# A change to a kernel

A Trainium2 kernel in raw Bass. Each change is traced through the code before it is run; then its result is given, and at the end why.

## The inputs

From the reference program:

~~~python
D_MODEL = 1024
BATCH = 1
SEQ = 256
DEPTH = 1
N_MEM = 256
N_HEADS_A = 8
HEAD_DIM_A = 64
WIDTH_A = N_HEADS_A * HEAD_DIM_A
DILATED_PATTERNS = ((128, 1), (512, 4), (2048, 16))
N_HEADS_B = 8
QK_NOPE_DIM = 64
QK_ROPE_DIM = 32
V_DIM_B = 64
WIDTH_B = N_HEADS_B * V_DIM_B
Q_LORA_RANK = 256
KV_LORA_RANK = 128
ROPE_THETA = 10000.0
MIX_WIDTH = WIDTH_A + WIDTH_B
IN_PROJ_WIDTH = 3 * WIDTH_A + Q_LORA_RANK + KV_LORA_RANK + QK_ROPE_DIM
NUM_BUCKETS = 32
MAX_DISTANCE = 1024
N_HEADS_MEM = 4
HEAD_DIM_MEM = D_MODEL // N_HEADS_MEM
N_EXPERTS = 32
TOP_K = 4
D_EXPERT = D_MODEL
SWIGLU_LIMIT = 7.0
SWIGLU_ALPHA = 1.702
EXPERT_BLOCK = 256
Q_BLOCK = 128
EPS = 1e-6
NEG_INF = -1e30
kernel_name = "hybrid_dilated_mla_moe_encoder"
_drawn_inputs = setup_inputs
def setup_inputs(seed: int = 0) -> dict:
    key = jax.random.key(seed)
    ks = jax.random.split(key, 32)
    f32 = jnp.float32
    L = DEPTH
    def nrm(k, shape, scale):
        return jax.random.normal(k, shape, f32) * scale
    def gain(k, shape):
        return 1.0 + 0.05 * jax.random.normal(k, shape, f32)
    x = nrm(ks[0], (BATCH, SEQ, D_MODEL), 1.0)
    mem = nrm(ks[1], (BATCH, N_MEM, D_MODEL), 1.0)
    positions = (jnp.arange(SEQ, dtype=jnp.int32)[None, :]
                 + jax.random.randint(ks[2], (BATCH, 1), 0, 1024, dtype=jnp.int32))
    return {
        "x": x,
        "mem": mem,
        "positions": positions,
        "g_mix": gain(ks[3], (L, D_MODEL)),
        "w_in": nrm(ks[4], (L, D_MODEL, IN_PROJ_WIDTH), D_MODEL ** -0.5),
        "g_q_a": gain(ks[5], (L, Q_LORA_RANK)),
        "w_q_b": nrm(ks[6], (L, Q_LORA_RANK, N_HEADS_B * (QK_NOPE_DIM + QK_ROPE_DIM)), Q_LORA_RANK ** -0.5),
        "g_kv_a": gain(ks[7], (L, KV_LORA_RANK)),
        "w_kv_b": nrm(ks[8], (L, KV_LORA_RANK, N_HEADS_B * (QK_NOPE_DIM + V_DIM_B)), KV_LORA_RANK ** -0.5),
        "rel_bias": nrm(ks[9], (NUM_BUCKETS, N_HEADS_A), 0.5),
        "g_out_a": gain(ks[10], (L, WIDTH_A)),
        "g_out_b": gain(ks[11], (L, WIDTH_B)),
        "w_o": nrm(ks[12], (L, MIX_WIDTH, D_MODEL), MIX_WIDTH ** -0.5),
        "g_xattn": gain(ks[13], (L, D_MODEL)),
        "g_mem": gain(ks[14], (L, D_MODEL)),
        "w_mq": nrm(ks[15], (L, D_MODEL, D_MODEL), D_MODEL ** -0.5),
        "w_mkv": nrm(ks[16], (L, D_MODEL, 2 * D_MODEL), D_MODEL ** -0.5),
        "w_mo": nrm(ks[17], (L, D_MODEL, D_MODEL), D_MODEL ** -0.5),
        "g_moe": gain(ks[18], (L, D_MODEL)),
        "w_router": nrm(ks[19], (L, D_MODEL, N_EXPERTS), D_MODEL ** -0.5),
        "b_router": nrm(ks[20], (L, N_EXPERTS), 0.01),
        "w_gate_up": nrm(ks[21], (L, N_EXPERTS, D_MODEL, 2 * D_EXPERT), D_MODEL ** -0.5),
        "b_gate_up": nrm(ks[22], (L, N_EXPERTS, 2 * D_EXPERT), 0.02),
        "w_down": nrm(ks[23], (L, N_EXPERTS, D_EXPERT, D_MODEL), D_EXPERT ** -0.5),
        "b_down": nrm(ks[24], (L, N_EXPERTS, D_MODEL), 0.02),
        "g_final": gain(ks[25], (D_MODEL,)),
    }
def setup_inputs(seed=0):
    import zlib
    import numpy as np
    out = dict(_drawn_inputs(seed))
    spreads = {}
    factors = {'g_xattn': 3.959, 'g_mem': 2.746, 'b_gate_up': 6.829, 'b_down': 7.861, 'b_router': 3.597}
    for name, (base, spread) in spreads.items():
        noise = np.random.default_rng([zlib.crc32(name.encode()), seed]).standard_normal(out[name].shape)
        drawn = base * np.exp(spread * noise) if base else spread * noise
        out[name] = __import__('jax').numpy.asarray(drawn.astype(out[name].dtype))
    for name, factor in factors.items():
        out[name] = (out[name] * factor).astype(out[name].dtype)
    return out
~~~

## The kernel

This version passes the check below. Parts that the changes do not touch are left out, as marked.

~~~python
import concourse.bass as bass
from concourse import mybir
from contextlib import ExitStack
import numpy as np
P = 128
D = 1024
SEQ = 256
TT = SEQ // P
KC = D // P
HEADS, DH = 8, 64
WA = HEADS * DH
QL, KVL = 256, 128
ROPE, NOPE = 32, 64
DQB = NOPE + ROPE
ZW = 3 * WA + QL + KVL + ROPE
ZN = ZW // 4
MH, MDH = 4, 256
NB = 32
NE, TOPK = 32, 4
BLK = 64
NOVF = SEQ * TOPK // BLK
NITEM = NE + NOVF
ROWS = 2
SLOT = ROWS * 2048
NGU, NDN = KC // ROWS, KC // (2 * ROWS)
NCH = NGU + NDN
NSLOT = 12
LEAD = 2
PAIRED = range(7, 27)
QUARTERED = (NSLOT, NSLOT + NGU, NSLOT + NCH)
LAST_UP, LAST_DOWN = (NE - 1) * NCH + NGU - 1, NE * NCH - 1
EPS = 1e-6
NORMS = ("x", "mem", "z", "o", "h", "h2", "f")
MEANS = {"x": 1, "mem": 2, "z": 3, "o": 4, "h": 5, "h2": 6, "f": 8}
SCALES = {"x": 1, "z": 2, "h": 3, "h2": 4, "f": 6}
BIG = 4096.0
LIMIT, ALPHA = 7.0, 1.702
PATTERNS = ((128, 1), (512, 4), (2048, 16))
LARGE = (8, 15, 27, 50, 91, 166, 305, 559)
FROM = list(range(8)) + list(LARGE)
ORDER = list(range(15, 0, -1)) + [0] + list(range(17, 32))
STEPS = [-1e9] + [1 - FROM[b + 1] for b in range(14, 0, -1)] + [0] + [FROM[b - 16] for b in range(17, 32)]
C_ID = 0
C_UP = C_ID + P
C_IOTA = C_UP + P
C_EXP = C_IOTA + SEQ
C_STEP = C_EXP + NE
C_FREQ = C_STEP + 1
C_MOD = C_FREQ + ROPE // 2
C_ITEM = C_MOD + NE
C_END = C_ITEM + NITEM
G_MIX, G_X, G_MEM, G_MOE, G_OUT, G_QA, G_KVA = 0, 8, 16, 24, 32, 40, 42
G_END = 43
FRONT = 64
EXTRA = 512
# ... lines 56 to 71 left out
def encoder_kernel(nc, x, xT, mem, pos, pos_col, posk, consts, log_counts, w_in, w_q_b, w_kv_b, rel_cur, rel_prev, w_o,
# ... lines 73 to 76 left out
    ALU = mybir.AluOpType
    ACT = mybir.ActivationFunctionType
    X = mybir.AxisListType.X
    ctx = ExitStack()
    with ctx:
        def sb(name, cols, dt=f32):
            return ctx.enter_context(nc.sbuf_tensor(name, [P, cols], dt))
        ring = sb("ring", NSLOT * SLOT)
        h = sb("h", TT * D)[:, :].rearrange("p (t d) -> p t d", t=TT)
        work = sb("work", FRONT + 2048 + 2048 + EXTRA)
# ... lines 87 to 92 left out
        trig = sb("trig", 6 * 32)
        def region(r, lo, n):
            return ring[:, r * SLOT + lo:r * SLOT + lo + n]
        def col_area(lo, n):
            return work[:, FRONT + 0 + lo:FRONT + 0 + lo + n]
        def pair_area(lo, n):
            return region(11, lo, n)
        def turn_area(lo, n):
            return work[:, FRONT + 2048 + lo:FRONT + 2048 + lo + n]
        def extra_area(lo, n):
            return work[:, FRONT + 4096 + lo:FRONT + 4096 + lo + n]
        def prob_area(lo, n):
            return region(7, lo, n)
        def spl(ap, t):
            return ap.rearrange("p (t d) -> p t d", t=t)
        def slot(j):
            return region(j % NSLOT, 0, SLOT)
        def slot_pair(j):
            return region(j % NSLOT, 0, 2 * SLOT)
        def pair_first(j):
            return j // NCH in PAIRED and j % 2 == 0 and j % NSLOT < NSLOT - 1
        def pieces(j):
            return 4 if j in QUARTERED else 0 if pair_second(j) else 1
        def pair_second(j):
            return j % 2 == 1 and pair_first(j - 1)
        def loads_before(j):
            return sum(pieces(i) for i in range(j % NSLOT, j, NSLOT))
        def up_rows(j, k):
            return slot(j + k // ROWS)[:, k % ROWS * 2 * D:(k % ROWS + 1) * 2 * D]
        def down_rows(j, f):
            return slot(j + NGU + f // (2 * ROWS))[:, f % (2 * ROWS) * D:(f % (2 * ROWS) + 1) * D]
        def over(ap, shape):
            return ap.to_broadcast(shape)
        ident = cst[:, C_ID:C_ID + P]
        def win(k, lo=0, n=ZW):
            return region((8, 9, 0, 1)[k // 2], k % 2 * ZW + lo, n)
        z = spl(region(8, 0, TT * ZW), TT)
        bias = region(9, 0, TT * HEADS * SEQ).rearrange("p (t h k) -> p t h k", t=TT, h=HEADS)
        qb = spl(region(0, 0, TT * HEADS * DQB), TT)
        k96 = spl(region(0, 1536, TT * HEADS * DQB), TT)
        v_b = spl(region(0, 3072, TT * WA), TT)
        wmo = spl(ring[:, 8 * SLOT:8 * SLOT + KC * D], KC)
        def wmkv(k):
            return region((2, 3, 4, 5)[k // 2], k % 2 * 2 * D, 2 * D)
        wo = spl(ring[:, 2 * SLOT:2 * SLOT + KC * D], KC)
        wmq = spl(ring[:, 4 * SLOT:4 * SLOT + KC * D], KC)
        kT_flat = region(10, 0, KC * SEQ)
        kT_mem = spl(kT_flat, KC)
# ... lines 141 to 152 left out
        xgT = gate_s = col_area(0, 512)
        hT = sig_s = col_area(512, 512)
        o_s = col_area(1024, 512)
        xg_s = col_area(1536, 512)
# ... lines 157 to 163 left out
        bdn = turn_area(0, D)[96:96 + NE, :]
        g_row = region(NE * NCH % NSLOT, 0, D)
        spare = turn_area(0, TT * D)
        qT_a = spl(turn_area(0, 4 * SEQ), 4)
# ... lines 168 to 175 left out
        NL = 4
        NPAIR, NSET = HEADS, 3
# ... lines 178 to 188 left out
        quad = ctx.enter_context(nc.psum_tensor("quad", [P, 2048], f32))
        bank = [quad[:, 512 * i:512 * (i + 1)] for i in range(4)]
        y_banks = ctx.enter_context(nc.psum_tensor("y_banks", [P, 2048], f32))
        bank += [y_banks[:, 512 * i:512 * (i + 1)] for i in range(4)]
        score_banks = quad[:, :].rearrange("p (j g t k) -> p j g t k", j=2, g=2, t=TT)
        names = """
# ... lines 195 to 204 left out
            xg_copied xgT_mm mask_ready rank_mm gate_in gate_e gates_ready gtT_mm gtT_ready counts_ready
            chunks_used parts_used gathered xg_ready scattered hid_mm hid_ready out_copied gsel_mm gsel_ready
            pick_ready bsel_ready gtok_ready gate_ready sig_ready up_ready gu_ready hmid_ready bgu_ready
            y_done f_sq f_scaled fin_pool fin_ready
        """.split()
        S = {n: ctx.enter_context(nc.semaphore(n)) for n in names}
        ld_eighth = [ctx.enter_context(nc.semaphore(f"ld_eighth{k}")) for k in range(KC)]
        ld_mkv = [ctx.enter_context(nc.semaphore(f"ld_mkv{k}")) for k in range(KC)]
        ld_tail = {LAST_UP: ld_eighth[0:4], LAST_DOWN: ld_eighth[4:8]}
        ld_slot = [ctx.enter_context(nc.semaphore(f"ld_slot{i}")) for i in range(NSLOT)]
        def rt2(lo, n):
            return rt[:, lo:lo + TT * n].rearrange("p (t n) -> p t n", t=TT)
        lg = rt2(0, NE)
        small = turn_area(1988, 47)
# ... lines 219 to 232 left out
        first_i, last0_i, items_i = (kept[:, 288 + i:289 + i].bitcast(i32) for i in range(3))
        def st(lo, n):
            return stat[:, lo:lo + n]
        stats_of = {n: (st(16 * i, 4), st(16 * i + 4, 4), st(16 * i + 8, 4), st(16 * i + 12, 4))
                    for i, n in enumerate(NORMS)}
        nwt = st(112, 4)
        NU = 2 * HEADS * TT
# ... lines 240 to 248 left out
        WO_BANKS = (0, 1, 2, 3, 6, 4, 5, 7)
        def sums_through(c):
            return c + 1 - (c // 4 + 1)
        block = ctx.enter_context(nc.Block())
        @block.sync
        def _(sp):
# ... lines 255 to 271 left out
            for k in range(KC):
                sp.dma_start(wmkv(k), w_mkv[k * P:(k + 1) * P, :]).then_inc(ld_mkv[k], 16)
                if k == 1:
                    sp.dma_start(wqb, w_q_b.rearrange("(c p) n -> p c n", p=P)).then_inc(S["ld_lora"], 16)
                    sp.dma_start(wkvb, w_kv_b).then_inc(S["ld_lora"], 16)
            wgu = w_gate_up.rearrange("e c p n -> c p e n")
            wdn = w_down.rearrange("e c p n -> c p e n")
            def load_chunk(j):
                e, c = divmod(j, NCH)
                src = wgu[c // 2, :, e, :] if c < NGU else wdn[0, :, e, :]
                sp.dma_start(slot(j), src[:, c % 2 * SLOT:(c % 2 + 1) * SLOT]).then_inc(ld_slot[j % NSLOT], 16)
            def load_quarter(j, q, landed):
                e, c = divmod(j, NCH)
                src = wgu[c // 2, :, e, :] if c < NGU else wdn[0, :, e, :]
                lo = c % 2 * SLOT + q * D
                sp.dma_start(slot(j)[:, q * D:(q + 1) * D], src[:, lo:lo + D]).then_inc(landed, 16)
            sp.wait_ge(S["bias_mm"], 32)
            load_chunk(1)
# ... lines 290 to 303 left out
            sp.dma_start(bdn, b_down).then_inc(S["ld_late"], 16)
            load_chunk(4)
            load_chunk(5)
            sp.wait_ge(S["sm_mm"], MH * TT)
            sp.wait_ge(S["bgu_ready"], 1)
            load_chunk(6)
            sp.wait_ge(S["om_mm"], MH)
            load_chunk(7)
            load_chunk(10)
            sp.wait_ge(S["wm_mm"], 4)
            load_chunk(8)
            sp.wait_ge(S["wm_mm"], 5)
            load_chunk(9)
            sp.wait_ge(S["rt_mm"], 2)
            sp.wait_ge(S["h2_sq"], 4)
            load_chunk(11)
            def last_of(e):
                return sp.value_load(last_i[0:1, e:e + 1], min_val=0, max_val=NITEM - 1)
            def refill_in_quarters(j, lasts):
                e, c = divmod(j - NSLOT, NCH)
                for q in range(4):
                    if q < 3:
                        sp.wait_ge(S["parts_used"], lasts[e] * 6 + (3 * (c // NGU) + q + 1))
                    else:
                        slot_free(j, lasts)
                    load_quarter(j, q, ld_slot[j % NSLOT])
            def slot_free(j, lasts):
                e, c = divmod(j - NSLOT, NCH)
                sp.wait_ge(S["chunks_used"], lasts[e] * NCH + (c + 1))
            sp.wait_ge(S["counts_ready"], 1)
            lasts = {0: sp.value_load(last0_i[0:1, :], min_val=0, max_val=NITEM - 1)}
            for e in range(LEAD, NE):
                if e == LEAD + 1:
                    sp.wait_ge(S["ends_ready"], 1)
                if e > LEAD:
                    lasts = {e - LEAD: last_of(e - LEAD)}
                for j in range(e * NCH, (e + 1) * NCH):
                    if pair_first(j):
                        slot_free(j + 1, lasts)
                        src = wgu[j % NCH // 2, :, e, :] if j % NCH < NGU else wdn[0, :, e, :]
                        sp.dma_start(slot_pair(j), src).then_inc(ld_slot[j % NSLOT], 16)
                    elif j in QUARTERED:
                        refill_in_quarters(j, lasts)
                    elif j in ld_tail:
                        slot_free(j, lasts)
                        for q in range(4):
                            load_quarter(j, q, ld_tail[j][q])
                    elif not pair_second(j):
                        slot_free(j, lasts)
                        load_chunk(j)
            slot_free(NE * NCH, {NE - LEAD: last_of(NE - LEAD)})
            sp.dma_start(g_row, g_final.rearrange("(a n) -> a n", a=1).to_broadcast([P, D])).then_inc(S["ld_wr"], 16)
            for i, (t, n) in enumerate(((1, 0), (0, 1), (1, 1), (0, 0))):
                if (t, n) == (0, 1):
                    sp.wait_ge(S["fin_pool"], 1)
                else:
                    sp.wait_ge(S["fin_ready"], (1, None, 2, 3)[i])
                sp.dma_start(out[t * P:(t + 1) * P, n * 512:(n + 1) * 512], h[:, t, n * 512:(n + 1) * 512]).then_inc(S["st_out"], 16)
            sp.wait_ge(S["st_out"], 16 * 4)
        @block.scalar
        def _(act):
# ... lines 365 to 371 left out
            def root(of, n):
                ms, y0 = stats_of[of][1][:, 0:n], stats_of[of][2][:, 0:n]
                act.wait_ge(S["ms_ready"], MEANS[of])
                act.activation(y0, ms, ACT.Sqrt).then_inc(S["root_ready"], 1)
            def fetch_table(i, func):
                act.activation(stat[:, 212 + i:213 + i], stats_of["x"][3][:, 0:1], func)
# ... lines 378 to 390 left out
            for i in range(0, 8, 2):
                act.wait_ge(S["z_mm"], i + 1)
                act.activation(z[:, i // 4, (i % 4) * ZN:(i % 4 + 1) * ZN], bank[i][:, 0:ZN], ACT.Copy,
                               scale=stats_of["x"][3][:, i // 4:i // 4 + 1]).then_inc(S["z_act"], 1)
            act.wait_ge(S["z_act"], 4)
# ... lines 396 to 402 left out
            def mem_keys(j, b):
                act.wait_ge(S["kT_mm"], j + 1)
                act.activation(kT_mem[:, 2 * j:2 * j + 2, :], spl(bank[b][:, :], 2), ACT.Copy).then_inc(S["kT_ready"], 1)
            def mem_values_out(j, b):
                act.wait_ge(S["v_mm"], j + 1)
                t, n = divmod(j, 2)
                act.activation(v_mem[:, t, n * 512:(n + 1) * 512], bank[b][:, :], ACT.Copy).then_inc(S["v_ready"], 1)
            mem_keys(0, 6)
            mem_keys(1, 7)
            act.wait_ge(S["rs_ready"], SCALES["z"])
            for j in range(4):
                act.wait_ge(S["qb_mm"], j + 1)
                t, n = divmod(j, 2)
                act.activation(qb[:, t, n * 384:(n + 1) * 384], bank[j][:, 0:384], ACT.Copy,
                               scale=stats_of["z"][3][:, t:t + 1]).then_inc(S["qb_ready"], 1)
            for j in range(2):
                act.wait_ge(S["aT_mm"], j + 1)
                act.activation(qT_a[:, 2 * j:2 * j + 2, :], spl(bank[j][:, :], 2), ACT.Copy,
                               scale=-DH ** -0.5).then_inc(S["qTa_ready"], 1)
            mem_keys(2, 4)
# ... lines 423 to 425 left out
            for j in range(4):
                act.wait_ge(S["q96_mm"], j + 1)
                act.activation(qT96[0:DQB, 2 * j:2 * j + 2, :], spl(bank[j][0:DQB, :], 2), ACT.Copy,
                               scale=DQB ** -0.5).then_inc(S["q96_ready"], 1)
            for j in range(4):
                act.wait_ge(S["k96_mm"], j + 1)
                act.activation(kT96[0:DQB, 2 * j:2 * j + 2, :], spl(bank[4 + j][0:DQB, :], 2), ACT.Copy).then_inc(S["k96_ready"], 1)
            def exponentials(c):
                act.wait_ge(S["s_read"], c + 1)
                if c >= 4:
                    act.wait_ge(S["pT_mm"], c - 2)
                for g in range(2):
                    for t in range(TT):
                        u = 4 * c + 2 * g + t
                        src = score[c % NSET][:, g, t, :] if c < 4 else score_banks[:, c % 2, g, t, :]
                        ins = act.activation(score[c % NSET][:, g, t, :], src, ACT.Exp, bias=nmax[:, u:u + 1],
                                             scale=-1.0 if c < 4 else 1.0, accum_out=den[:, u:u + 1])
                ins.then_inc(S["e_ready"], 1)
            def transposed(c):
                act.wait_ge(S["pT_mm"], c + 1)
                if c >= 2:
                    act.wait_ge(S["pv_mm"], c - 1)
                act.activation(probT[:, c % 2, 0, :, :], spl(bank[4][:, :], 2), ACT.Copy).then_inc(S["pT_act"], 1)
            def pair_out(c):
                act.wait_ge(S["pv_mm"], c + 1)
                o = bank[6][:, 0:SEQ]
                act.activation(oT[:, c, :], o, ACT.Copy, scale=gain[:, G_OUT + c:G_OUT + c + 1]).then_inc(S["oT_ready"], 1)
                dst = square_s[:, c % 2, :] if c % 4 else square_sum[:, c // 4, :]
                if c >= 2 and (c - 2) % 4:
                    act.wait_ge(S["oss_pool"], sums_through(c - 2))
                act.activation(dst, o, ACT.Square).then_inc(S["osq_ready"], 1)
# ... lines 457 to 473 left out
            for j in range(4):
                act.wait_ge(S["qm_mm"], j + 1)
                act.activation(qT_m[:, 2 * j:2 * j + 2, :], spl(bank[4 + j][:, :], 2), ACT.Copy,
                               scale=MDH ** -0.5).then_inc(S["qm_ready"], 1)
            def mem_transposed(v):
                act.wait_ge(S["pmT_mm"], v + 1)
                if v >= 2:
                    act.wait_ge(S["om_mm"], v - 1)
                act.activation(probT_m[:, v % 2, :, :], spl(bank[2 + v % 2][:, :], 2), ACT.Copy).then_inc(S["pmT_ready"], 1)
            def mem_out(v):
                act.wait_ge(S["om_mm"], v + 1)
                act.activation(oT_m[:, 2 * v:2 * v + 2, :], spl(bank[4 + v % 2][:, :], 2), ACT.Copy).then_inc(S["om_ready"], 1)
            act.wait_ge(S["rs_ready"], SCALES["h"])
            for u in range(MH * TT):
# ... lines 488 to 490 left out
                act.activation(prob_m[:, u % NL, :], bank[(0, 1, 6, 7)[u % 4]][:, 0:SEQ], ACT.Exp, bias=nm8[:, u:u + 1],
                               scale=stats_of["h"][3][:, u % TT:u % TT + 1],
                               accum_out=dn8[:, u:u + 1]).then_inc(S["em_ready"], 1)
                if u % TT == 1 and u >= 3:
                    mem_transposed(u // TT - 1)
                if u == 7:
# ... lines 497 to 501 left out
            def half_squared(t, n):
                act.wait_ge(S["h2_ready"], 2 * t + n + 1)
                act.activation(square_late[n], h[:, t, n * 512:(n + 1) * 512], ACT.Square, scale=D ** -0.5,
                               accum_out=stats_of["h2"][0][:, 2 * t + n:2 * t + n + 1]).then_inc(S["h2_sq"], 1)
            def token_root(t):
                act.wait_ge(S["ms_ready"], MEANS["h2"] + t)
                act.activation(stats_of["h2"][2][:, t:t + 1], stats_of["h2"][1][:, t:t + 1], ACT.Sqrt).then_inc(S["root_ready"], 1)
# ... lines 509 to 511 left out
                token_root(t)
            def gathered_copy(w):
                act.wait_ge(S["gathered"], w + 1)
                act.activation(xg_s, bank[2][:, :], ACT.Copy).then_inc(S["xg_copied"], 1)
            act.wait_ge(S["gate_in"], 1)
            for t in range(TT):
                act.activation(eg[:, t, :], top[:, t, 0:TOPK], ACT.Exp, bias=nmax0[:, t:t + 1],
                               accum_out=esum[:, t:t + 1])
                act.activation(ex[:, t, :], lg[:, t, :], ACT.Exp, bias=nmax0[:, t:t + 1]).then_inc(S["gate_e"], 1)
            gathered_copy(0)
            act.wait_ge(S["gtT_mm"], 1)
            act.activation(gT, bank[2][0:NE, 0:SEQ], ACT.Copy).then_inc(S["gtT_ready"], 1)
            act.wait_ge(S["counts_ready"], 1)
            items = act.value_load(items_i[0:1, :], min_val=NE, max_val=NITEM - 1)
            with act.Fori(0, items) as w:
                act.wait_ge(S["gate_ready"], w + 1)
                act.activation(sig_s, gate_s, ACT.Sigmoid, scale=ALPHA).then_inc(S["sig_ready"], 1)
                gathered_copy(w + 1)
                act.wait_ge(S["hid_mm"], w + 1)
                act.activation(hT, bank[2][:, :], ACT.Copy).then_inc(S["hid_ready"], 1)
                act.wait_ge(S["chunks_used"], w * NCH + NCH)
                act.wait_ge(S["scattered"], w + 1)
                act.activation(o_s, bank[3][:, :], ACT.Copy).then_inc(S["out_copied"], 1)
                act.wait_ge(S["gsel_mm"], w + 1)
                act.activation(gsel, bank[2][:, 0:TT * P], ACT.Copy).then_inc(S["gsel_ready"], 1)
            fetch_table(4, ACT.Sqrt)
            ss, ms, y0, rs = stats_of["f"]
            act.wait_ge(S["y_done"], 1)
            act.activation(spare[:, 0:512], bank[4][:, :], ACT.Square, scale=D ** -0.5,
                           accum_out=ss[:, 0:1]).then_inc(S["f_sq"], 1)
            act.wait_ge(S["y_done"], 2)
            act.activation(col_area(0, D), y_banks[:, D:2 * D], ACT.Square, scale=D ** -0.5,
                           accum_out=ss[:, 2:3]).then_inc(S["f_sq"], 1)
            root("f", 2)
            act.wait_ge(S["rs_ready"], SCALES["f"])
            act.activation(h[:, 0, 512:D], bank[5][:, :], ACT.Copy, scale=rs[:, 0:1]).then_inc(S["f_scaled"], 1)
        @block.gpsimd
        def _(pool):
# ... lines 550 to 563 left out
        def _(dve):
            links = [0]
            def link(ins):
                links[0] += 1
                ins.then_inc(S["vec_chain"], 1)
                dve.wait_ge(S["vec_chain"], links[0])
            def mean_square(of, n, width):
                ss, ms = stats_of[of][0][:, 0:n], stats_of[of][1][:, 0:n]
                dve.tensor_scalar(ms, ss, 1.0 / width, EPS, ALU.mult, ALU.add).then_inc(S["ms_ready"], 1)
            def refine(of, n):
                ms, y0, rs = (a[:, 0:n] for a in stats_of[of][1:4])
                nw = nwt[:, 0:n]
                dve.wait_ge(S["root_ready"], MEANS[of])
                link(dve.reciprocal(y0, y0))
                link(dve.tensor_tensor(nw, ms, y0, ALU.mult))
                link(dve.tensor_tensor(nw, nw, y0, ALU.mult))
                link(dve.tensor_scalar(nw, nw, -0.5, 1.5, ALU.mult, ALU.add))
                link(dve.tensor_tensor(rs, nw, y0, ALU.mult))
                return rs
            def with_gain(dst, src, col, n, m):
                return dve.tensor_tensor(dst, src, over(gain[:, col:col + n].unsqueeze(2), [P, n, m]), ALU.mult)
            def gained(dst, mm, ready, col, banks, tiles=range(TT)):
                for i in [2 * t + b for t in tiles for b in range(2)]:
                    t, b = divmod(i, 2)
                    dve.wait_ge(mm, i + 1)
                    with_gain(dst[:, 4 * b:4 * b + 4, t * P:(t + 1) * P], spl(bank[banks[i]][:, :], 4),
                              col + 4 * b, 4, P).then_inc(ready, 1)
# ... lines 591 to 605 left out
            def bucket_steps(half_no):
                n = SEQ // 8
                keys = posk_f[:, half_no * n:(half_no + 1) * n]
                dve.scalar_tensor_tensor(steps[half_no], over(keys.unsqueeze(2), [P, n, SEQ]), cst[:, C_STEP:C_STEP + 1],
                                         over(posrow[:, :].unsqueeze(1), [P, n, SEQ]), ALU.subtract,
                                         ALU.is_ge).then_inc(S["steps_ready"], 1)
# ... lines 612 to 663 left out
            for j in range(4):
                t, n = divmod(j, 2)
                dve.wait_ge(S["kvb_mm"], j + 1)
                src = bank[4 + j][:, :].rearrange("p (h n) -> p h n", h=4)
                kd = k96[:, t, :].rearrange("p (h n) -> p h n", h=HEADS)
                vd = v_b[:, t, :].rearrange("p (h n) -> p h n", h=HEADS)
                r = rs[:, 2 + t:3 + t]
                dve.tensor_scalar(kd[:, 4 * n:4 * n + 4, 0:NOPE], src[:, :, 0:NOPE], r, None, ALU.mult)
                dve.tensor_scalar(vd[:, 4 * n:4 * n + 4, :], src[:, :, NOPE:NOPE + DH], r, None, ALU.mult).then_inc(S["kvb_ready"], 1)
            for j in range(2):
                dve.wait_ge(S["aT_mm"], 3 + j)
# ... lines 675 to 701 left out
            def bias_out(f):
                hf, t, c = f // 16, f // 8 % 2, f % 8
                dve.wait_ge(S["bias_mm"], f + 1)
                k0 = hf * P + c * 16
                dve.tensor_reduce(bias[:, t, :, k0:k0 + 16].rearrange("p h k -> p k h"),
                                  bank[f % 4][:, 0:384].rearrange("p (k h s) -> p k h s", k=16, s=3), X,
                                  ALU.add).then_inc(S["bias_ev"], 1)
            def add_counts(hf, t):
                dve.wait_ge(S["bias_ev"], 16 * hf + 8 * t + 8)
                part_of = bias[:, t, :, hf * P:(hf + 1) * P]
                lo = t * SEQ + hf * P
                dve.tensor_tensor(part_of, part_of, over(log_m[:, lo:lo + P].unsqueeze(1), [P, HEADS, P]),
                                  ALU.subtract).then_inc(S["counts_in"], 1)
# ... lines 715 to 725 left out
            def score_minima(c):
                dve.wait_ge(S["s_mm"], c + 1)
                if c >= NSET:
                    dve.wait_ge(S["pT_mm"], c - 2)
                for g in range(2):
                    for t in range(TT):
                        u = 4 * c + 2 * g + t
                        ins = dve.tensor_tensor_reduce(score[c % NSET][:, g, t, :], score_banks[:, c % 2, g, t, :],
                                                       bias[:, t, 2 * c + g, :], 1.0, 3.0e38, ALU.add, ALU.min,
                                                       nmax[:, u:u + 1])
                ins.then_inc(S["s_read"], 1)
            def score_maxima(c):
                dve.wait_ge(S["s_mm"], c + 1)
                dve.tensor_reduce(nmax[:, 4 * c:4 * c + 4], score_banks[:, c % 2, :, :, :].rearrange("p g t k -> p (g t) k"),
                                  X, ALU.max, negate=True).then_inc(S["s_read"], 1)
            def normalise(c):
                dve.wait_ge(S["e_ready"], c + 1)
                r4 = rden[:, 4 * c:4 * c + 4]
                link(dve.reciprocal(r4, den[:, 4 * c:4 * c + 4]))
                e4 = score[c % NSET].rearrange("p g t k -> p (g t) k")
                dve.tensor_tensor(e4, e4, over(r4.unsqueeze(2), [P, 4, SEQ]), ALU.mult).then_inc(S["p_ready"], 1)
            def transposed(c):
                dve.wait_ge(S["pT_mm"], c + 1)
                if c >= 2:
                    dve.wait_ge(S["pv_mm"], c - 1)
                dve.tensor_copy(probT[:, c % 2, 1, :, :], spl(bank[5][:, :], 2)).then_inc(S["pT_vec"], 1)
# ... lines 752 to 765 left out
            def mixed_gained(t, b):
                dve.wait_ge(S["hT_mm"], 2 * t + b + 1)
                with_gain(hT_s[:, 4 * b:4 * b + 4, t * P:(t + 1) * P], spl(bank[2 * t + b][:, :], 4),
                          G_X + 4 * b, 4, P).then_inc(S["hTs_ready"], 1)
# ... lines 770 to 787 left out
            def mem_normalise(u):
                dve.wait_ge(S["em_ready"], u + 1)
                link(dve.reciprocal(rd8[:, u:u + 1], dn8[:, u:u + 1]))
                dve.tensor_scalar(prob_m[:, u % NL, :], prob_m[:, u % NL, :], rd8[:, u:u + 1], None,
                                  ALU.mult).then_inc(S["pm_ready"], 1)
# ... lines 793 to 807 left out
            def residual(j):
                t, n = divmod(j, 2)
                dve.wait_ge(S["wm_mm"], j + 1 if j < 3 else 5)
                hs = h[:, t, n * 512:(n + 1) * 512]
                dve.tensor_tensor(hs, bank[(0, 1, 6, 7)[j]][:, :], hs, ALU.add).then_inc(S["h2_ready"], 1)
            def columns(t, b):
                dve.wait_ge(S["h3T_mm"], 2 * t + b + 1)
                with_gain(h3T[t][:, 4 * b:4 * b + 4, :], spl(bank[2 + 2 * t + b][:, :], 4),
                          G_MOE + 4 * b, 4, P).then_inc(S["h3T_ready"], 1)
            def token_rs(t):
                ss, ms, y0, rs = stats_of["h2"]
                nw = nwt[:, t:t + 1]
                dve.wait_ge(S["h2_sq"], 2 * t + 2)
                dve.scalar_tensor_tensor(ms[:, t:t + 1], ss[:, 2 * t:2 * t + 1], EPS, ss[:, 2 * t + 1:2 * t + 2], ALU.add,
                                         ALU.add).then_inc(S["ms_ready"], 1)
                dve.wait_ge(S["root_ready"], MEANS["h2"] + t)
                link(dve.reciprocal(y0[:, t:t + 1], y0[:, t:t + 1]))
                link(dve.scalar_tensor_tensor(nw, ms[:, t:t + 1], y0[:, t:t + 1], y0[:, t:t + 1], ALU.mult, ALU.mult))
                link(dve.tensor_scalar(nw, nw, -0.5, 1.5, ALU.mult, ALU.add))
                dve.tensor_tensor(rs[:, t:t + 1], nw, y0[:, t:t + 1], ALU.mult).then_inc(S["rs_ready"], 1)
                dve.wait_ge(S["rs_ready"], SCALES["h2"] + t)
            def top_experts(t):
                dve.wait_ge(S["rt_mm"], t + 1)
                link(dve.scalar_tensor_tensor(lg[:, t, :], bank[t][:, 0:NE], stats_of["h2"][3][:, t:t + 1], brow, ALU.mult,
                                              ALU.add))
                link(dve.max(top[:, t, :], lg[:, t, :]))
                link(dve.max_index(topi[:, t, :], top[:, t, :], lg[:, t, :]))
                link(dve.tensor_tensor(oh[t], over(cst[:, C_EXP:C_EXP + NE].unsqueeze(1), [P, TOPK, NE]),
                                       over(topi[:, t, 0:TOPK].unsqueeze(2), [P, TOPK, NE]), ALU.is_equal))
                dve.tensor_reduce(mask_bf[:, t, :], oh[t].rearrange("p j e -> p e j"), X, ALU.max).then_inc(S["mask_ready"], 1)
                dve.wait_ge(S["mask_ready"], t + 1)
                link(dve.tensor_scalar(unset[:, t, :], mask_bf[:, t, :], BIG, -BIG, ALU.mult, ALU.add))
            def choose(e, off):
                for t in range(TT):
                    dve.tensor_scalar(pick[:, t, :], cst[:, bass.ds(off + C_IOTA, BLK)], place_e[:, t, bass.ds(e, 1)],
                                      stats_of["h2"][3][:, t:t + 1], ALU.is_equal, ALU.mult).then_inc(S["pick_ready"], 1)
            def choose_bias(e):
                dve.tensor_copy(bsel[0:96, :], over(cst[0:96, bass.ds(e + C_MOD, 1)], [96, BLK])).then_inc(S["bsel_ready"], 1)
            def gathered_out(w, parts=1):
                dve.wait_ge(S["xgT_mm"], w + 1)
                halves = gain[:, G_MOE:G_MOE + KC].rearrange("p (n c) -> p c n", n=2)
                m = 4 // parts
                for i in range(0, 4, m):
                    dve.tensor_tensor(xgT.rearrange("p (c n s) -> p c n s", c=4, n=2)[:, i:i + m, :, :],
                                      bank[3][:, :].rearrange("p (c n s) -> p c n s", c=4, n=2)[:, i:i + m, :, :],
                                      over(halves[:, i:i + m, :].unsqueeze(3), [P, m, 2, BLK]), ALU.mult).then_inc(S["xg_ready"], 1)
# ... lines 854 to 905 left out
            with dve.Fori(0, items) as w:
# ... lines 907 to 912 left out
                choose(e_nxt, off_nxt)
                dve.wait_ge(S["chunks_used"], w * NCH + 1)
                choose_bias(e_nxt)
                dve.wait_ge(S["chunks_used"], w * NCH + NGU)
                dve.tensor_scalar(gate_s, bank[0][:, :], LIMIT, None, ALU.min).then_inc(S["gate_ready"], 1)
                dve.tensor_scalar(up_s, bank[1][:, :], LIMIT, -LIMIT, ALU.min, ALU.max).then_inc(S["up_ready"], 1)
# ... lines 919 to 931 left out
            def out_scaled(t, n):
                dve.scalar_tensor_tensor(h[:, t, n * 512:(n + 1) * 512], bank[4 + 2 * t + n][:, :], rs[:, t:t + 1],
                                         g_row[:, n * 512:(n + 1) * 512], ALU.mult, ALU.mult).then_inc(S["fin_ready"], 1)
# ... lines 935 to 949 left out
        def _(pe):
            mm = pe.matmul
            def transposes(src, ready, per, done, banks, tiles=range(TT)):
                for t in tiles:
                    if ready:
                        pe.wait_ge(ready, per * (t + 1))
                    for b in range(2):
                        for j in range(4):
                            c = 4 * b + j
                            ins = pe.transpose(bank[banks[2 * t + b]][:, j * P:(j + 1) * P],
                                               src[:, t, c * P:(c + 1) * P], ident)
                        ins.then_inc(done, 1)
# ... lines 962 to 986 left out
            def mem_keys(c, b):
                for k in range(KC):
                    if c == 0:
                        pe.wait_ge(ld_mkv[k], 16)
                    ins = mm(bank[b][:, c % 2 * SEQ:(c % 2 + 1) * SEQ], wmkv(k)[:, c * P:(c + 1) * P], nT[:, k, :],
                             start=(k == 0), stop=(k == KC - 1))
                if c % 2:
                    ins.then_inc(S["kT_mm"], 1)
            def mem_values_in(t, banks):
                for n in range(2):
                    for k in range(KC):
                        ins = mm(bank[banks[n]][:, :], nT[:, k, t * P:(t + 1) * P], wmkv(k)[:, D + n * 512:D + (n + 1) * 512],
                                 start=(k == 0), stop=(k == KC - 1))
                    ins.then_inc(S["v_mm"], 1)
# ... lines 1001 to 1024 left out
            def bias_fill(f):
                hf, t, c = f // 16, f // 8 % 2, f % 8
                if f >= 4:
                    pe.wait_ge(S["bias_ev"], f - 3)
                for k in range(4):
                    ins = mm(bank[f % 4][:, 96 * k:96 * (k + 1)], steps[hf][:, 4 * c + k, t * P:(t + 1) * P], delta4[:, :],
                             start=True, stop=True)
                ins.then_inc(S["bias_mm"], 1)
# ... lines 1033 to 1087 left out
            def probs_transposed(c):
                pe.wait_ge(S["p_ready"], c + 1)
                if c >= 1:
                    pe.wait_ge(S["pT_act"], c)
                    pe.wait_ge(S["pT_vec"], c)
                for g in range(2):
                    for t in range(TT):
                        for m in range(TT):
                            ins = pe.transpose(bank[4 + g][:, m * SEQ + t * P:m * SEQ + (t + 1) * P],
                                               score[c % NSET][:, g, t, m * P:(m + 1) * P], ident)
                ins.then_inc(S["pT_mm"], 1)
# ... lines 1099 to 1111 left out
            def late_values(n, ks):
                if ks[0] == 0:
                    pe.wait_ge(S["v_ready"], n + 2)
                for k in ks:
                    ins = mm(bank[7][:, :], nT[:, k, P:2 * P], wmkv(k)[:, D + n * 512:D + (n + 1) * 512],
                             start=(k == 0), stop=(k == KC - 1))
                if ks[-1] == KC - 1:
                    ins.then_inc(S["v_mm"], 1)
            def mixed_out(j, ks=range(4)):
                t, g, n = j // 4, j // 2 % 2, j % 2
                for k in ks:
                    ins = mm(bank[WO_BANKS[j]][:, :], oT[:, 4 * g + k, t * P:(t + 1) * P],
                             wo[:, 4 * g + k, n * 512:(n + 1) * 512], start=(k == 0), stop=(k == 3))
                if ks[-1] == 3:
                    ins.then_inc(S["wo_mm"], 1)
            def mixed_columns(t, b):
                pe.wait_ge(S["h_ready"], 4 * t + 3 + b)
                for j in range(4):
                    c = 4 * b + j
                    ins = pe.transpose(bank[2 * t + b][:, j * P:(j + 1) * P], h[:, t, c * P:(c + 1) * P], ident)
                ins.then_inc(S["hT_mm"], 1)
            def mem_queries(c, ks):
                for k in ks:
                    ins = mm(bank[4 + c // 2][:, c % 2 * SEQ:(c % 2 + 1) * SEQ], wmq[:, k, c * P:(c + 1) * P], hT_s[:, k, :],
                             start=(k == 0), stop=(k == KC - 1))
                if c % 2 and ks[-1] == KC - 1:
                    ins.then_inc(S["qm_mm"], 1)
# ... lines 1139 to 1158 left out
            for j in range(2, 8):
# ... lines 1160 to 1167 left out
                if j == 7:
# ... lines 1169 to 1171 left out
                    mixed_out(j, range(2, 4))
                else:
                    mixed_out(j)
                if j == 5:
# ... lines 1176 to 1188 left out
            def mem_scores(u):
                hd, t = divmod(u, TT)
                if u < MH:
                    pe.wait_ge(S["qm_ready"], u + 1 if u >= 2 else hd + 1)
                if u in (2, 3):
                    pe.wait_ge(S["qm_ready"], 4)
# ... lines 1195 to 1201 left out
            def mem_probs(hd):
                pe.wait_ge(S["pm_ready"], 2 * hd + 2)
                if hd >= 2:
                    pe.wait_ge(S["pmT_ready"], hd - 1)
                for t in range(TT):
                    for m in range(TT):
                        ins = pe.transpose(bank[2 + hd % 2][:, m * SEQ + t * P:m * SEQ + (t + 1) * P],
                                           prob_m[:, (2 * hd + t) % NL, m * P:(m + 1) * P], ident)
                ins.then_inc(S["pmT_mm"], 1)
            def mem_values(hd):
                pe.wait_ge(S["pmT_ready"], hd + 1)
                if hd >= 2:
                    pe.wait_ge(S["om_ready"], hd - 1)
                for j in range(2):
                    for m in range(TT):
                        c = 2 * hd + j
                        ins = mm(bank[4 + hd % 2][:, j * SEQ:(j + 1) * SEQ], v_mem[:, m, c * P:(c + 1) * P],
                                 probT_m[:, hd % 2, m, :], start=(m == 0), stop=(m == TT - 1))
                ins.then_inc(S["om_mm"], 1)
# ... lines 1221 to 1232 left out
            def memory_out(j, ks):
                t, n = divmod(j, 2)
                for k in ks:
                    ins = mm(bank[(0, 1, 6, 7)[j]][:, :], oT_m[:, k, t * P:(t + 1) * P],
                             wmo[:, k, n * 512:(n + 1) * 512], start=(k == 0), stop=(k == KC - 1))
                return ins
            def columns(t, b):
                pe.wait_ge(S["h2_ready"], 2 * t + b + 1)
                for c in range(4 * b, 4 * b + 4):
                    ins = pe.transpose(bank[2 + 2 * t + b][:, c % 4 * P:(c % 4 + 1) * P], h[:, t, c * P:(c + 1) * P], ident)
                ins.then_inc(S["h3T_mm"], 1)
            def router(t, b):
                pe.wait_ge(S["h3T_ready"], 2 * t + b + 1)
                for k in range(4 * b, 4 * b + 4):
                    ins = mm(bank[t][:, 0:NE], h3T[t][:, k, :], wr[:, k, :], start=(k == 0), stop=(k == KC - 1))
                return ins
            def residual_in(t, n):
                pe.wait_ge(S["h2_ready"], 2 * t + n + 1)
                mm(bank[4 + 2 * t + n][:, :], ident, h[:, t, n * 512:(n + 1) * 512], start=True, stop=False,
                   skip_group_check=True)
# ... lines 1253 to 1276 left out
            def gather(first=False):
                for t in range(TT):
                    if first:
                        pe.wait_ge(S["pick_ready"], t + 1)
                    for n in range(2):
                        ins = mm(bank[2][n * BLK:(n + 1) * BLK, :], pick[:, t, :], h[:, t, n * 512:(n + 1) * 512],
                                 start=(t == 0), stop=(t == TT - 1))
                ins.then_inc(S["gathered"], 1)
            def gathered_columns(w):
                pe.wait_ge(S["xg_copied"], w + 1)
                for c in range(4):
                    ins = pe.transpose(bank[3][:, c * P:(c + 1) * P], xg_s[:, c * P:(c + 1) * P], ident)
                ins.then_inc(S["xgT_mm"], 1)
            def scatter(tiles=range(TT), last=False):
                for t in tiles:
                    for n in range(2):
                        lo = n * BLK
                        ins = mm(bank[4 + 2 * t + n][:, :], gsel[lo:lo + BLK, t * P:(t + 1) * P], o_s[lo:lo + BLK, :],
                                 start=False, stop=last, skip_group_check=True)
                return ins
            def biases(w):
                pe.wait_ge(S["bsel_ready"], w + 1)
                for n in range(4):
                    lo = n % 2 * BLK
                    mm(bank[n // 2][lo:lo + BLK, :], bsel[0:96, :], bgu[0:96, n * 512:(n + 1) * 512], start=True, stop=False)
            def chunk_in(j):
                if pair_second(j):
                    j -= 1
                if j not in ld_tail:
                    pe.wait_ge(ld_slot[j % NSLOT], 16 * (loads_before(j) + pieces(j)))
            def quarter_in(j, q):
                if j in ld_tail:
                    pe.wait_ge(ld_tail[j][q], 32)
            def item(w, j):
                pe.wait_ge(S["xg_ready"], w + 1)
                for k in range(KC):
                    if k == 2:
                        pe.wait_ge(S["xg_ready"], w + 2)
                    if k % ROWS == 0:
                        chunk_in(j + k // ROWS)
                    for n in range(4):
                        if n % 2 == 0:
                            quarter_in(j + k // ROWS, k % ROWS * 2 + n // 2)
                        lo = n % 2 * BLK
                        ins = mm(bank[n // 2][lo:lo + BLK, :], xgT[:, k % 4 * P + k // 4 * BLK:k % 4 * P + k // 4 * BLK + BLK],
                                 up_rows(j, k)[:, n * 512:(n + 1) * 512], start=False, stop=(k == KC - 1))
                        if j < LEAD * NCH and n % 2 and 2 * k + n // 2 < 3:
                            ins.then_inc(S["parts_used"], 1)
                    if k % ROWS == ROWS - 1:
                        ins.then_inc(S["chunks_used"], 1)
                pe.wait_ge(S["gsel_ready"], w + 1)
                pe.wait_ge(S["pick_ready"], w * TT + 2 * TT)
                gather()
                pe.wait_ge(S["out_copied"], w + 1)
                scatter().then_inc(S["scattered"], 1)
                gathered_columns(w + 1)
                pe.wait_ge(S["hmid_ready"], w + 1)
                for c in range(4):
                    ins = pe.transpose(bank[2][:, c * P:(c + 1) * P], h_s[:, c * P:(c + 1) * P], ident)
                ins.then_inc(S["hid_mm"], 1)
                biases(w + 1)
                pe.wait_ge(S["xg_ready"], w + 3)
                pe.wait_ge(S["hid_ready"], w + 1)
                for f in range(KC):
                    if f % (2 * ROWS) == 0:
                        chunk_in(j + NGU + f // (2 * ROWS))
                    quarter_in(j + NGU + f // (2 * ROWS), f % (2 * ROWS))
                    lhs = hT[:, f % 4 * P + f // 4 * BLK:f % 4 * P + f // 4 * BLK + BLK]
                    for n in range(2):
                        ins = mm(bank[3][n * BLK:(n + 1) * BLK, :], lhs,
                                 down_rows(j, f)[:, n * 512:(n + 1) * 512], start=(f == 0), stop=(f == KC - 1))
                    if j < LEAD * NCH and f < 2 * ROWS - 1:
                        ins.then_inc(S["parts_used"], 1)
                    if f % (2 * ROWS) == 2 * ROWS - 1:
                        ins.then_inc(S["chunks_used"], 1)
                pe.wait_ge(S["gtok_ready"], w + 1)
                for t in range(TT):
                    ins = pe.transpose(bank[2][:, t * P:(t + 1) * P], gtok[:, t, :, :].rearrange("p n s -> p (n s)"), ident)
                ins.then_inc(S["gsel_mm"], 1)
            def end_of(e):
                return pe.value_load(end_i[0:1, e:e + 1], min_val=1, max_val=NITEM - 1)
            residual_in(1, 1)
            gather(first=True)
            pe.wait_ge(S["counts_ready"], 1)
            first = pe.value_load(first_i[0:1, :], min_val=1, max_val=NITEM - 1)
            gathered_columns(0)
            pe.wait_ge(S["gates_ready"], 2)
            for t in range(TT):
                ins = pe.transpose(bank[2][0:NE, t * P:(t + 1) * P], gates_e[:, t, :], ident)
            ins.then_inc(S["gtT_mm"], 1)
            biases(0)
# ... lines 1368 to 1370 left out
            def down_biases():
                pe.wait_ge(S["gtT_ready"], 1)
                pe.wait_ge(S["ld_late"], 64)
                for t in range(TT):
                    for n in range(2):
                        ins = mm(bank[4 + 2 * t + n][:, :], gT[:, t * P:(t + 1) * P], bdn[:, n * 512:(n + 1) * 512],
                                 start=False, stop=False, skip_group_check=True)
            pe.wait_ge(S["ends_ready"], 1)
            for e in range(1, NE):
                if e == NE // 2:
                    down_biases()
                with pe.Fori(end_of(e - 1), end_of(e)) as w:
                    item(w, e * NCH)
            items = end_of(NE - 1)
            pe.wait_ge(S["out_copied"], items + 1)
# ... lines 1386 to 1388 left out
def kernel(x, mem, positions, g_mix, w_in, g_q_a, w_q_b, g_kv_a, w_kv_b, rel_bias, g_out_a, g_out_b, w_o,
# ... lines 1390 to 1393 left out
    def cols(g):
        return np.asarray(g).reshape(-1, P).T
    def by_partition(w, chunks):
        w = np.asarray(w)
        return w.reshape(NE, chunks, -1, P, w.shape[-1]).transpose(0, 1, 3, 2, 4).reshape(NE, chunks, P, -1)
    def by_column(a):
        return a.T.reshape(KC, P, SEQ).transpose(1, 0, 2).reshape(P, KC * SEQ)
# ... lines 1401 to 1407 left out
    ins = {
# ... lines 1409 to 1412 left out
        "rel_cur": np.tile(rel_cur, (P // NB, 1)), "rel_prev": np.tile(rel_prev, (P // NB, 1)),
        "w_o": w_o[0], "w_mq": w_mq[0], "w_mkv": w_mkv[0], "w_mo": w_mo[0],
        "w_router": w_router[0], "b_router": b_router[0], "w_gate_up": by_partition(w_gate_up[0], NGU // 2),
        "b_gate_up": b_gate_up[0], "w_down": by_partition(w_down[0], NDN // 2), "b_down": b_down[0], "g_final": g_final,
    }
    nc = bacc.Bacc("TRN2", target_bir_lowering=False, num_devices=1, dynamic_dma_scratch_size=1024)
    arrays, args = {}, []
    for name, a in ins.items():
        a = np.ascontiguousarray(a)
        arrays[f"in_{name}"] = a
        args.append(nc.dram_tensor(f"in_{name}", a.shape, mybir.dt.from_np(a.dtype), kind="ExternalInput").ap())
    args.append(nc.dram_tensor("out", (SEQ, D), mybir.dt.float32, kind="ExternalOutput").ap())
# ... lines 1425 to 1428 left out
~~~

## The check

Each version is built for the chip and then run in the instruction-level simulator with its race detector on. The run must end, and the outputs must be finite and agree with the reference within bounds. A version can fail by a data race, a semaphore race, a deadlock, NaN or inf, wrong values, a read of memory that it has not written, or a refusal by the build. The simulator fills memory that was never written with NaN and refuses most reads of bytes that still belong to an earlier tile.

## Change 1, to the kernel above

~~~diff
--- before.py
+++ after.py
@@ -27,7 +27,7 @@
 NSLOT = 12
 LEAD = 2
 PAIRED = range(7, 27)
-QUARTERED = (NSLOT, NSLOT + NGU, NSLOT + NCH)
+HALVED = (NSLOT, NSLOT + 1, NSLOT + 2)
 LAST_UP, LAST_DOWN = (NE - 1) * NCH + NGU - 1, NE * NCH - 1
 EPS = 1e-6
 NORMS = ("x", "mem", "z", "o", "h", "h2", "f")
@@ -112,7 +112,7 @@
         def pair_first(j):
             return j // NCH in PAIRED and j % 2 == 0 and j % NSLOT < NSLOT - 1
         def pieces(j):
-            return 4 if j in QUARTERED else 0 if pair_second(j) else 1
+            return 2 if j in HALVED else 0 if pair_second(j) else 1
         def pair_second(j):
             return j % 2 == 1 and pair_first(j - 1)
         def loads_before(j):
@@ -319,14 +319,16 @@
             load_chunk(11)
             def last_of(e):
                 return sp.value_load(last_i[0:1, e:e + 1], min_val=0, max_val=NITEM - 1)
-            def refill_in_quarters(j, lasts):
+            def refill_in_halves(j, lasts):
                 e, c = divmod(j - NSLOT, NCH)
-                for q in range(4):
-                    if q < 3:
-                        sp.wait_ge(S["parts_used"], lasts[e] * 6 + (3 * (c // NGU) + q + 1))
+                src = wgu[c // 2, :, e + LEAD, :]
+                for q in range(2):
+                    if q == 0:
+                        sp.wait_ge(S["parts_used"], lasts[e] * 3 + (c + 1))
                     else:
                         slot_free(j, lasts)
-                    load_quarter(j, q, ld_slot[j % NSLOT])
+                    lo = c % 2 * SLOT + q * 2 * D
+                    sp.dma_start(slot(j)[:, q * 2 * D:(q + 1) * 2 * D], src[:, lo:lo + 2 * D]).then_inc(ld_slot[j % NSLOT], 16)
             def slot_free(j, lasts):
                 e, c = divmod(j - NSLOT, NCH)
                 sp.wait_ge(S["chunks_used"], lasts[e] * NCH + (c + 1))
@@ -342,8 +344,8 @@
                         slot_free(j + 1, lasts)
                         src = wgu[j % NCH // 2, :, e, :] if j % NCH < NGU else wdn[0, :, e, :]
                         sp.dma_start(slot_pair(j), src).then_inc(ld_slot[j % NSLOT], 16)
-                    elif j in QUARTERED:
-                        refill_in_quarters(j, lasts)
+                    elif j in HALVED:
+                        refill_in_halves(j, lasts)
                     elif j in ld_tail:
                         slot_free(j, lasts)
                         for q in range(4):
@@ -527,8 +529,9 @@
                 act.wait_ge(S["gate_ready"], w + 1)
                 act.activation(sig_s, gate_s, ACT.Sigmoid, scale=ALPHA).then_inc(S["sig_ready"], 1)
                 gathered_copy(w + 1)
-                act.wait_ge(S["hid_mm"], w + 1)
-                act.activation(hT, bank[2][:, :], ACT.Copy).then_inc(S["hid_ready"], 1)
+                for i in range(2):
+                    act.wait_ge(S["hid_mm"], w * 2 + (i + 1))
+                    act.activation(hT[:, 256 * i:256 * (i + 1)], bank[2][:, 256 * i:256 * (i + 1)], ACT.Copy).then_inc(S["hid_ready"], 1)
                 act.wait_ge(S["chunks_used"], w * NCH + NCH)
                 act.wait_ge(S["scattered"], w + 1)
                 act.activation(o_s, bank[3][:, :], ACT.Copy).then_inc(S["out_copied"], 1)
@@ -1320,7 +1323,7 @@
                         lo = n % 2 * BLK
                         ins = mm(bank[n // 2][lo:lo + BLK, :], xgT[:, k % 4 * P + k // 4 * BLK:k % 4 * P + k // 4 * BLK + BLK],
                                  up_rows(j, k)[:, n * 512:(n + 1) * 512], start=False, stop=(k == KC - 1))
-                        if j < LEAD * NCH and n % 2 and 2 * k + n // 2 < 3:
+                        if j == 0 and k in (0, 2, 4) and n == 3:
                             ins.then_inc(S["parts_used"], 1)
                     if k % ROWS == ROWS - 1:
                         ins.then_inc(S["chunks_used"], 1)
@@ -1333,11 +1336,13 @@
                 pe.wait_ge(S["hmid_ready"], w + 1)
                 for c in range(4):
                     ins = pe.transpose(bank[2][:, c * P:(c + 1) * P], h_s[:, c * P:(c + 1) * P], ident)
-                ins.then_inc(S["hid_mm"], 1)
+                    if c % 2:
+                        ins.then_inc(S["hid_mm"], 1)
                 biases(w + 1)
                 pe.wait_ge(S["xg_ready"], w + 3)
-                pe.wait_ge(S["hid_ready"], w + 1)
                 for f in range(KC):
+                    if f in (0, 2):
+                        pe.wait_ge(S["hid_ready"], w * 2 + (f // 2 + 1))
                     if f % (2 * ROWS) == 0:
                         chunk_in(j + NGU + f // (2 * ROWS))
                     quarter_in(j + NGU + f // (2 * ROWS), f % (2 * ROWS))
@@ -1345,8 +1350,6 @@
                     for n in range(2):
                         ins = mm(bank[3][n * BLK:(n + 1) * BLK, :], lhs,
                                  down_rows(j, f)[:, n * 512:(n + 1) * 512], start=(f == 0), stop=(f == KC - 1))
-                    if j < LEAD * NCH and f < 2 * ROWS - 1:
-                        ins.then_inc(S["parts_used"], 1)
                     if f % (2 * ROWS) == 2 * ROWS - 1:
                         ins.then_inc(S["chunks_used"], 1)
                 pe.wait_ge(S["gtok_ready"], w + 1)
~~~

### Trace

1. Hunks in order.
 - Constants: `QUARTERED` (12, 16, 18) becomes `HALVED` (12, 13, 14).
 - `pieces`: 2 for those j.
 - sync: `refill_in_halves` writes ring slots 0, 1, 2 in two DMAs each. It waits on `parts_used` and `chunks_used`, and increments `ld_slot[0..2]`.
 - sync loop: calls the new routine.
 - scalar: `hT` is copied from `bank[2]` in two column halves, with two waits on `hid_mm` and two increments of `hid_ready` per item.
 - tensor up loop: `parts_used` is incremented only for j == 0, k in (0, 2, 4), n == 3.
 - tensor transposes: `hid_mm` is incremented after c = 1 and c = 3.
 - tensor down loop: the `hid_ready` wait is split over f = 0 and f = 2, and the `parts_used` increments are removed.

2. Do the halves hold the right weights? NGU = 4, NDN = 2, NCH = 6, SLOT = 4096, D = 1024. For j = 12, 13, 14, `divmod(j - NSLOT, NCH)` gives e = 0 and c = 0, 1, 2. `src = wgu[c // 2, :, e + LEAD, :]` then takes expert 2, pairs 0, 0, 1. `lo` is 0 and 2048 for c = 0, 4096 and 6144 for c = 1, 0 and 2048 for c = 2. Each DMA moves 2048 columns on both sides. `load_chunk(13)` would read columns 4096 to 8191 of pair 0, which are the same bytes. The source is right.

3. Is the first half free when `parts_used` reaches its target? Row k of chunk c = k // 2 sits at column k % 2 * 2048. Rows k = 0, 2, 4 are therefore the first halves of chunks 0, 1, 2. The n = 3 matmul is the last one reading such a row. It increments once, so each item of expert 0 adds 3, and item `lasts[0]` reaches `lasts[0] * 3 + (c + 1)` at chunk c. Example with last 0: values 1, 2, 3. With last 1: 4, 5, 6. The Trainium skill's TensorE page says matmuls start and complete in program order, so the n = 0, 1, 2 reads are finished too. The second half waits on `slot_free`, that is `chunks_used` ≥ `lasts[0] * 6 + c + 1`, incremented by the odd row. No overwrite follows. The expert-0 loop call is among the left-out lines after `biases(0)`; the other experts use `item(w, e * NCH)`, and j = 0 is what the count needs.

4. Does any wait still want the old `parts_used` counts? Chunks 16 and 18 now fall to `elif not pair_second(j): slot_free(j, lasts); load_chunk(j)`. For 16, e = 0 and c = 4, with `lasts` keyed 0. For 18, `lasts` is keyed 1 and `divmod(6, 6)` gives (1, 0). Experts 0 and 1 are read with existing keys. The removed down increments fed only the old routine among the printed lines.

5. Do the reads of the slots wait for enough? For j = 12, `loads_before` is pieces(0) = 1, so the wait is 16 * (1 + 2) = 48: one whole load and both halves. The same holds for 13 and 14. For j = 24 the count is 1 + 2 + 1 = 4, or 64. For j = 16 it is 16 * 2 = 32, one old and one new load. For j = 18, slot 6, it is also 32. Two halves may be in flight on one semaphore, but only the full 48 is waited for. The earlier wait on 16 by expert 0's items is passed before `parts_used` can release the first half.

6. Does the split of `hid_ready` cover each read of `hT`? The stationary operand is `hT[:, f % 4 * P + f // 4 * BLK ...]`. f = 0 starts at column 0, f = 1 at 128, f = 2 at 256, f = 3 at 384, f = 4 at 64, f = 7 at 448. f = 0 waits for 2w + 1, which covers columns 0 to 255; f = 2 waits for 2w + 2, which covers the rest. At w = 0 the values are 1 and 2; at w = 10 they are 21 and 22. `hid_mm` gains 2 per item and the scalar waits are 2w + 1 and 2w + 2, so the counts agree and nothing hangs. `hT` shares bytes with `sig_s`, whose use in forming the hidden values is in left-out VectorE lines; `hmid_ready` precedes the first transpose.

7. What happens in `bank[2]` between the two increments? TensorE writes `bank[2][:, c * P:(c + 1) * P]` for c = 0, 1, 2, 3, all four within one 2 KiB bank (512 fp32 columns) on 128 partitions. Before the change, `hid_mm` followed c = 3, so the copy started after the last write. Now the c = 1 transpose releases
 `act.activation(hT[:, 0:256], bank[2][:, 0:256], ACT.Copy)`
 while TensorE goes straight on to c = 2 and c = 3, with no wait in between. The columns differ (0 to 255 against 256 to 511), so no byte is shared and the values written would be right.

8. Is any line ordering c = 2 or c = 3 against that read? In the item, the next TensorE wait after the transposes is inside `biases(w + 1)` on `bsel_ready`, past c = 3. `hid_ready` is waited for only at f = 0 and f = 2. On the scalar side the first copy waits only for 2w + 1. Nothing orders the two. The Trainium skill's PSUM page says a TensorE write and a ScalarE read on one bank and quadrant at once collide even at disjoint columns, that the hardware does not stall, and that the reader mostly gets wrong data. All four quadrants are shared here. The overlap is not rare: the copy becomes ready as c = 1 completes, when two 128-column transposes remain, and it recurs for every item.

9. Does the rest of `bank[2]` stay clean? `gather()` is followed by `gathered_columns(w + 1)`, which waits for `xg_copied` before the transposes. The second half copy waits for c = 3. The gsel transposes come after f = 2's wait for 2w + 2. The remaining orderings hold.

10. Weighing. The slot refills, counts and operands close. The halved copy leaves ScalarE reading `bank[2]` while TensorE writes it, unordered, from item 0 on. The forecast is a PSUM bank conflict reported as a data race. The remaining doubt is whether the detector works by bank or by bytes, since no bytes overlap.

Verdict before the run: it fails with a data race (chance of passing: 20 in 100).

### Result

The version failed with a data race.

~~~text
PsumBankConflict: PSUM bank conflict (core 0): Activation READ(quad) and the earlier PE WRITE(quad) both use PSUM bank 2, partitions 0-31, and nothing orders them: the earlier instruction is PE instruction #809 and engine Activation is only synchronized with PE instructions through #807.
Prior Instruction I-3142 :  PE Matmult out=[dt.float32@quad_set+1408:[[2048, 128], [1, 128]]] in=[dt.float32@cst_set:[[641, 128], [1, 128]], dt.float32@work_set+4544:[[4672, 128], [1, 128]]] start_tensor_calc=True stop_tensor_calc=True is_transpose=True tile_size=(128, 128) tile_position=(0, 0)  update:S[hid_mm]++1
Current Instruction I-1253 : ACT Activation wait:S[hid_mm]>=R[Activation_tmp_1250] out=[dt.float32@work_set+576:[[4672, 128], [1, 256]]] in=[dt.float32@quad_set+1024:[[2048, 128], [1, 256]], 0, 1, 0] func=ActivationFunctionType.Copy  update:S[hid_ready]++1
~~~

## Trying a fix

Steps 7 and 8 found it. PE #809 writes quad+1408, the c = 3 transpose; Activation reads quad+1024, bank 2, synchronized only through #807, c = 1. A repair must order c = 2 after the first copy's `hid_ready`, with `biases(w + 1)` filling the gap.

~~~diff
--- before.py
+++ after.py
@@ -1336,8 +1336,10 @@
                 pe.wait_ge(S["hmid_ready"], w + 1)
                 for c in range(4):
+                    if c == 2:
+                        biases(w + 1)
+                        pe.wait_ge(S["hid_ready"], w * 2 + 1)
                     ins = pe.transpose(bank[2][:, c * P:(c + 1) * P], h_s[:, c * P:(c + 1) * P], ident)
                     if c % 2:
                         ins.then_inc(S["hid_mm"], 1)
-                biases(w + 1)
                 pe.wait_ge(S["xg_ready"], w + 3)
                 for f in range(KC):
~~~

The first copy needs only `hid_mm` at 2w + 1, so the new wait closes no cycle, and c = 2 and c = 3 now follow that read of bank 2. The moved biases write banks 0 and 1, still after `hmid_ready`. The later wait at f = 0 becomes redundant. The remaining risk is a left-out VectorE line that waits on `hid_mm` or `hid_ready` by the old counts, or a refill fault hidden so far; both look less likely than a pass. Chance of passing: 84 in 100.

The patched version passed the check.

The patch cures the fault in the simulator; the patched version was not run on a chip. Both half copies stay, but c = 2 and c = 3 no longer overlap the first one. "A repair must order c = 2" is too strong: the first copy could wait for c = 3, losing its early start. "Needs only `hid_mm` at 2w + 1" omits `gathered_copy(w + 1)` ahead of it; its `gathered` increment precedes the transposes, so no cycle arises.

## Why change 1 failed

The deciding rule is in the Trainium skill's PSUM page: two engines on one bank and quadrant must be ordered whatever their columns. In the kernel before the change, `ins.then_inc(S["hid_mm"], 1)` stood after the loop over c, so the copy followed the last transpose. A chip would be harmed if the accesses coincide: the page gives error 1004 and mostly wrong data for the reader.

The trace in hindsight. The forecast was right. Steps 7 and 8 decided it and hold.

Step 10's doubt, whether the detector works by bank or by bytes, is settled: disjoint columns of one bank are reported. Step 3's call of `item` for expert 0 and step 6's use of `sig_s` rested on left-out lines. The refill in halves, its counts and the waits at f = 0 and f = 2, traced in steps 2 to 6, are unchanged in the patched version, where the added wait before c = 2 makes the one at f = 0 redundant. The trace named no second fault, and the run of the patched version showed none.

To carry over. When a copy out of PSUM is split so that its first half starts earlier, check which bank the producer is still writing: unordered accesses to one bank and quadrant by any two of TensorE, ScalarE and VectorE conflict, even at disjoint columns.
